# A change to a kernel

A Trainium2 kernel in raw Bass. Each change is traced through the code before it is run; then its result is given, and at the end why.

## The inputs

From the reference program:

~~~python
D_MODEL = 1024
BATCH = 1
SEQ = 512
DEPTH = 2
GRID_W = 64
CTX_LEN = 256
POOL_W = 256
POOL_WINDOWS = (2, 4, 8, 16)
POOL_GROUP = POOL_W // len(POOL_WINDOWS)
CONV_W = 256
CONV_K = 31
DIFF_W = 256
DIFF_HEADS = 4
DIFF_DH = DIFF_W // (2 * DIFF_HEADS)
NA_W = 256
NA_HEADS = 4
NA_DH = NA_W // NA_HEADS
NA_ROWS = 8
NA_COLS = 16
D_MIX = POOL_W + CONV_W + DIFF_W + NA_W
D_FF = 2816
N_MOD = 9
ROPE_BASE = 10000.0
EPS = 1e-6
LN_EPS = 1e-5
Q_BLOCK = 128
NEG_INF = -1e30
OFF_POOL = 0
OFF_CONV = OFF_POOL + POOL_W
OFF_DIFF = OFF_CONV + 2 * CONV_W
OFF_NA = OFF_DIFF + 3 * DIFF_W
D_IN = OFF_NA + 3 * NA_W
kernel_name = "hybrid_parallel_mixer_dit_block"
_drawn_inputs = setup_inputs
def setup_inputs(seed: int = 0) -> dict:
    key = jax.random.key(seed)
    ks = jax.random.split(key, 23)
    nrm = lambda k, shape, s: jax.random.normal(k, shape, jnp.float32) * s
    L, D = DEPTH, D_MODEL
    return {
        'x': nrm(ks[0], (BATCH, SEQ, D), 1.0),
        'c': nrm(ks[1], (BATCH, D), 1.0),
        'ctx': nrm(ks[2], (BATCH, CTX_LEN, D), 1.0),
        'c_ctx': nrm(ks[3], (D,), 1.0),
        'w_mod': nrm(ks[4], (L, D, N_MOD * D), 0.5 * D ** -0.5),
        'b_mod': nrm(ks[5], (L, N_MOD * D), 0.02),
        'g_norm': 1.0 + nrm(ks[6], (L, 3, D), 0.1),
        'ffn_in': nrm(ks[7], (L, 2, D, 2 * D_FF), D ** -0.5),
        'ffn_out': nrm(ks[8], (L, 2, D_FF, D), D_FF ** -0.5),
        'w_in': nrm(ks[9], (L, D, D_IN), D ** -0.5),
        'w_out': nrm(ks[10], (L, D_MIX, D), D_MIX ** -0.5),
        'pool_w': nrm(ks[11], (L, len(POOL_WINDOWS), POOL_GROUP, POOL_GROUP), POOL_GROUP ** -0.5),
        'pool_scale': 1.0 + nrm(ks[12], (L, POOL_W), 0.1),
        'conv_dw': nrm(ks[13], (L, CONV_K, CONV_W), CONV_K ** -0.5),
        'conv_dw_b': nrm(ks[14], (L, CONV_W), 0.02),
        'conv_ln_g': 1.0 + nrm(ks[15], (L, CONV_W), 0.1),
        'conv_ln_b': nrm(ks[16], (L, CONV_W), 0.02),
        'conv_pw': nrm(ks[17], (L, CONV_W, CONV_W), CONV_W ** -0.5),
        'conv_pw_b': nrm(ks[18], (L, CONV_W), 0.02),
        'diff_lambda': nrm(ks[19], (L, 4, DIFF_DH), 0.1),
        'diff_subln_g': 1.0 + nrm(ks[20], (L, 2 * DIFF_DH), 0.1),
        'na_rpb': nrm(ks[21], (L, NA_HEADS, 2 * NA_ROWS - 1, 2 * NA_COLS - 1), 0.1),
        'g_final': 1.0 + nrm(ks[22], (D,), 0.1),
    }
def setup_inputs(seed=0):
    import zlib
    import numpy as np
    out = dict(_drawn_inputs(seed))
    spreads = {}
    factors = {'pool_scale': 2.944,
     'conv_dw_b': 8.0,
     'conv_ln_g': 3.703,
     'conv_ln_b': 23.158,
     'conv_pw_b': 8.0,
     'diff_lambda': 5.851,
     'diff_subln_g': 3.66,
     'na_rpb': 45.157}
    for name, (base, spread) in spreads.items():
        noise = np.random.default_rng([zlib.crc32(name.encode()), seed]).standard_normal(out[name].shape)
        drawn = base * np.exp(spread * noise) if base else spread * noise
        out[name] = jnp.asarray(drawn.astype(out[name].dtype))
    for name, factor in factors.items():
        out[name] = (out[name] * factor).astype(out[name].dtype)
    return out
~~~

## The kernel

This version passes the check below. Parts that the changes do not touch are left out, as marked.

~~~python
import math
import numpy as np
import concourse.bass as bass
from concourse import mybir
F32 = mybir.dt.float32
F32R = mybir.dt.float32r
ALU = mybir.AluOpType
ACT = mybir.ActivationFunctionType
AX_X = mybir.AxisListType.X
P = 128
D = 1024
LAYERS = 2
LAT = 512
CTX = 256
TOK = LAT + CTX
# ... lines 16 to 20 left out
GRID_W = 64
GRID_H = LAT // GRID_W
NA_COLS = 16
RPB_R = 15
# ... lines 25 to 28 left out
WC = W // P
HEADS = 4
DH = 64
DIFF_DH = 32
# ... lines 33 to 38 left out
POOL_U, CONV_A, CONV_G, DIFF_Q, DIFF_K, DIFF_V, NA_Q, NA_K, NA_V = range(0, 18, 2)
Z_UNITS = 18
# ... lines 41 to 59 left out
        self.name, self.layer, self.half, self.group = name, layer, half, group
        self.pairs, self.kc, self.tokens, self.first = pairs, kc, tokens, first
        self.next_kc = 0
        self.after_norm = name == "mix_in" or name == "up" and group == 0
def plan_phases():
    out, unit = [], 0
    def add(name, layer, half, group, pairs, kc, tokens):
# ... lines 67 to 72 left out
    for layer in range(LAYERS):
# ... lines 74 to 102 left out
def attention_steps(with_ctx):
# ... lines 104 to 107 left out
    for h in range(HEADS):
        tiles = [(t, False) for t in range(LAT // P)] + [(t, True) for t in range(CTX // P)] * with_ctx
        out += [("diff", h, (t,), c, n == len(tiles) - 1) for n, (t, c) in enumerate(tiles)]
    return out
def turned_at(steps, k):
    if 2 <= k < len(steps) + 2 and steps[k - 2][0] == "na":
        return k - 2
    if 3 <= k < len(steps) + 3 and steps[k - 3][0] == "diff":
        return k - 3
    return None
# ... lines 118 to 126 left out
def value_jobs(with_ctx):
    jobs, at = [], 0
    for pair in range(HEADS // 2):
        for part in range(na_steps(with_ctx)):
# ... lines 131 to 134 left out
            else:
                jobs.append(("na", pair, part, first, 1 if part == 2 else 2))
    for h in range(HEADS):
        at += LAT // P + with_ctx * (CTX // P)
        jobs.append(("diff", h, 0, at + 3, LAT // P + with_ctx * (CTX // P) if h < HEADS - 1 else 1))
    return jobs
def jobs_by(with_ctx, k):
    return sum(first + n <= k for *_, first, n in value_jobs(with_ctx))
def jobs_before(layer):
# ... lines 144 to 150 stand in the diff
    *(f"mod_first{b}" for b in range(MOD_FIRST)), "qk_hi", "qk_lo", "stacked0", "stacked1", "cond", *(f"x_in{m}" for m in range(DC)), "first_in", "first_pad", "first_square", "first_sum", "first_rows", "first_turn", "first_scale", "first_hi", "mod_quads", "mod_turned", "mod_diagonal", "quadsum",
    "inputs", "mixer_consts", "const_rows",
# ... lines 153 to 155 left out
    "early_done", "updated", "normed0", "normed1", "affine", "y_hi", "y_lo", "scale_ready", "gates_ready",
    "rope_tables", "rope_step", "rope_done", "lam_in", "lam_exp", "lam_step", "lam_ready",
# ... lines 158 to 164 stand in the diff
class Tally:
    def __init__(self, engine, sems):
        self.engine, self.sems, self.n = engine, sems, {}
    def wait(self, name, more=1):
        self.n[name] = self.n.get(name, 0) + more
        self.engine.wait_ge(self.sems[name], self.n[name])
# ... lines 171 to 175 left out
def trunk(nc, xT, cond, w_mod, b_mod, gains, g_final, w_up, w_down, w_in, w_out, pool_w, conv_pw,
          conv_vec, conv_taps, lam_in, subln, rpb, consts, rope, pool_inv, masks, out):
    sems = {name: nc.alloc_semaphore(name) for name in SEMAPHORES}
    cursor = [((nc.sbuf_base + 31) // 32) * 32]
    def place(name, shape, dtype=F32, at=None):
        size = 4 * int(np.prod(shape[1:]))
        at = (at + 31) // 32 * 32 if at is not None else None
        if at is None:
            at = cursor[0]
            cursor[0] = at + (size + 31) // 32 * 32
        return nc.alloc_sbuf_tensor_at(name, shape, dtype, offset=at)
# ... lines 187 to 210 left out
    eps_t = place("eps_t", [P, 2])
    ones_r = place("ones_r", [P, P], F32R)
# ... lines 213 to 221 stand in the diff
    sub_g = place("sub_g", [P, LAYERS])
    lam_rows = place("lam_rows", [P, LAYERS, 4, DIFF_DH])
    lam = place("lam", [P, 8])
    nmax = place("nmax", [P, 8])
    ctx_min = place("ctx_min", [P, 8])
# ... lines 227 to 261 left out
    probs_t = [place(f"probs_t{b}", [P, TOK // P, LAT], at=at) for b, at in enumerate((at_y, at_probs1))]
# ... lines 263 to 271 left out
    bands = [place(f"band{h}", [P, RPB_R - 1, GRID_W], at=at_free + h * 4 * (RPB_R - 1) * GRID_W) for h in range(3)]
# ... lines 273 to 278 left out
    places = [(at_mod, at_mod + chunk, at_h + DIFF_V * chunk, at_h + (DIFF_V + 1) * chunk),
              (at_sq, at_sq + chunk, at_rstd, at_ssq),
              (at_h + DIFF_Q * chunk, at_h + NA_K * chunk, at_h + (NA_K + 1) * chunk, at_h + DIFF_K * chunk)]
    places.append(places[1])
    stacks = [[place(f"stack{h}{i}", [P, TOK], F32R, at=at) for i, at in enumerate(tiles)] for h, tiles in enumerate(places)]
    mixed = [z[:, POOL_U, :], z[:, POOL_U + 1, :], z[:, CONV_A, :], z[:, CONV_G, :],
             z[:, DIFF_V, :], z[:, DIFF_V + 1, :], z[:, NA_Q, :], z[:, NA_Q + 1, :]]
    ps = nc.alloc_psum_tensor("ps", [P, 8 * 512], F32)
# ... lines 287 to 293 stand in the diff
    mod_ps = outs[:, 0:2 * MOD_COLS // QUAD]
    mod_turn = outs[:, 2 * MOD_COLS:4 * MOD_COLS].rearrange("p (t c) -> p t c", t=2)
    first_ps = outs[:, 0:2 * MOD_COLS]
# ... lines 297 to 302 stand in the diff
            return e_sb[:, 2 * (k % 2) + s, :]
        return (e_sb, e_more)[j // 2 % 2][:, 2 * (j % 2) + s, :]
# ... lines 305 to 310 left out
    def of_unit(s, tokens, flat):
        if flat or tokens < TOK:
            return slot[s][:, 0:tokens]
        return slot[s].rearrange("p (b c) -> p b c", b=2)[:, :, 0:EVEN]
# ... lines 315 to 346 left out
    with nc.Block() as block:
        @block.sync
        def _(sp):
            def load(dst, src, name="inputs"):
                sp.dma_start(dst, src).then_inc(sems[name], 16)
# ... lines 352 to 361 left out
            def stack_heads(layer):
                scored = scores_before(layer)
                per_head = diff_scores(layer) // HEADS
                for h in range(HEADS):
# ... lines 366 to 376 left out
                    for s in range(2):
# ... lines 378 to 382 left out
                        for tile, names in ((stacks[h][s], ("q_hi", "q_hi", "q_lo")), (stacks[h][2 + s], ("k_hi", "k_lo", "k_hi"))):
                            for r, name in enumerate(names):
                                src = parts[name]
                                n = nq if name[0] == "q" else TOK
                                sp.dma_start(tile[DIFF_DH * r:DIFF_DH * r + DIFF_DH, 0:n].bitcast(F32), src.bitcast(F32)).then_inc(sems[f"stacked{h % 2}"], 16)
# ... lines 388 to 390 left out
            for m in range(DC):
                load(x[:, m, :], xT[:, m, :], f"x_in{m}")
            for j in range(MOD_FIRST // 2):
                for b in (j, MOD_FIRST // 2 + j):
                    load(mod_start[:, b, :, :], w_mod[b], f"mod_first{b}")
                if j == 0:
                    for s in range(2):
                        fetch(PHASES[0], 0, s, wait=False)
# ... lines 399 to 405 stand in the diff
            load(sub_g[:, :], subln)
            load(lam_rows[:, :, :, :], lam_in.partition_broadcast(P))
# ... lines 408 to 422 left out
        def _(pool):
# ... lines 424 to 446 left out
            def mixer(layer, mods_before):
# ... lines 448 to 460 left out
                def step(instruction):
# ... lines 462 to 465 left out
                for c, inv in enumerate((act_buf, hid_buf)):
                    pool.wait_ge(sems[slot_free[c]], unit_pairs(layer, "mix_in") + POOL_U // 2 + 1)
# ... lines 468 to 482 left out
                    for g, buf in enumerate(halves):
                        rows = slice(DH * g, DH * g + DH)
                        for a, b, at in parts:
                            step(pool.tensor_tensor(inv[rows, a:b], buf[rows, at:at + b - a], inv[rows, a:b], ALU.mult))
                    pool.tensor_tensor(u[:, 0:n_out], inv[:, 0:n_out], u[:, 0:n_out], ALU.subtract).then_inc(sems["pool_d"], 1)
# ... lines 488 to 490 left out
                def load_band(h):
# ... lines 492 to 503 stand in the diff
                def qk_low(n_split, c):
                    pool.wait_ge(sems["qk_hi"], 4 * layer + n_split + 1)
                    w = TOK if c >= WC or layer < LAYERS - 1 else LAT
                    pool.tensor_tensor(qk_lo[:, c, 0:w], z[:, DIFF_Q + c, 0:w], qk_hi[c][:, 0:w].bitcast(F32),
                                       ALU.subtract).then_inc(sems["qk_lo"], 1)
                pool.wait_ge(sems["rope_done"], layer + 1)
                load_band(HEADS - 1)
                steps = attention_steps(layer < LAYERS - 1)
                for k, (kind, h, tiles, ctx, last) in enumerate(steps):
                    if k == 0:
                        t.wait("band_raw", 16 * 2)
# ... lines 515 to 519 left out
                    if k == SPLIT_STEPS[0] + 1:
                        for i, c in enumerate((NA_Q, NA_K)):
                            t.wait("na_hi")
                            w = LAT if c == NA_Q and layer == LAYERS - 1 else TOK
                            pool.tensor_tensor(na_lo[i][:, 0:w], z[:, c + 1, 0:w], na_hi[i][:, 0:w].bitcast(F32),
                                               ALU.subtract).then_inc(sems["na_lo"], 1)
                    keys = slice(LAT, TOK) if ctx else slice(0, TOK)
# ... lines 527 to 531 left out
                    pool.tensor_tensor(probs[:, keys], probs[:, keys], factor, ALU.mult).then_inc(sems["half_scaled"], 1)
                    if kind == "diff":
# ... lines 534 to 536 left out
                        pool.tensor_tensor(first[:, keys], first[:, keys], probs[:, keys], ALU.add).then_inc(sems["probs"], 1)
# ... lines 538 to 554 left out
        def _(act):
            t = Tally(act, sems)
            def split_hi(p, i, s, ahead):
# ... lines 558 to 562 left out
                act.activation(w_hi[s][:, 0:kc, :], raw[s][:, 0:kc, :], ACT.Copy).then_inc(sems["split_hi"], 1)
            def square(src, s, tokens, wait_buffer):
# ... lines 565 to 567 left out
            def root(tokens, half, sums=roots):
                a, b, _ = halves(tokens)[half]
                q = (b - a) // 4
                t.wait("norm_sum")
                act.activation(rquads[half][:, 0:q], sums[half][:, 0:q], ACT.Sqrt, bias=eps_t[:, 0:1], scale=1.0 / D).then_inc(sems["norm_sqrt"], 1)
# ... lines 573 to 597 left out
            def first_copy(j):
# ... lines 599 to 601 left out
                act.activation(first_rows[j % 2][:, :], first_ps, ACT.Copy).then_inc(sems["first_rows"], 1)
# ... lines 603 to 620 left out
            act.activation(cact_pad[:, :, 0:2], cact[:, :, :].rearrange("p t k -> p k t"), ACT.Copy).then_inc(sems["first_pad"], 1)
# ... lines 622 to 629 left out
            first_copy(0)
            for s in range(2):
# ... lines 632 to 639 stand in the diff
                pair0 = p.first // 2
                def body(i, ahead):
                    opening = p.after_norm and isinstance(i, int) and i == 0
# ... lines 643 to 645 left out
                    act.activation(like_unit(act_buf[:, 0:n], n, is_flat(p, i)), of_unit(0, n, is_flat(p, i)), ACT.Silu).then_inc(sems["slot_free0"], 1)
# ... lines 647 to 650 left out
                    act.activation(h_hi[:, i, 0:n], hid_buf[:, 0:n], ACT.Copy).then_inc(sems["hidden_hi"], 1)
# ... lines 652 to 659 left out
            def down(p, mods, squares):
# ... lines 661 to 663 left out
                def body(i, ahead):
                    for s in range(2):
                        split_hi(p, i, s, ahead)
                        if squares:
                            act.wait_ge(sems[slot_free[s]], i + (pair0 + 1))
# ... lines 669 to 678 left out
            def down_last(p, norm):
# ... lines 680 to 686 left out
                def second_square(s):
                    act.wait_ge(sems[slot_free[s]], p.first // 2 + i + 1)
# ... lines 689 to 702 left out
                def after_second(m):
                    if m == 4:
                        q = PHASES[PHASES.index(p) + 1]
                        split_hi(q, 0, 0, q.kc)
                        copy_input(q, 0, 0, LAT, ACT.Copy)
                make_y(*norm, p.tokens, after, after_second if early_units(norm) else None)
                ssq_made[0] += DC
# ... lines 710 to 719 stand in the diff
                def conv_squares():
                    for c in range(WC):
# ... lines 722 to 724 left out
                def conv_root():
                    t.wait("conv_var")
                    act.activation(conv_quad[:, 0:n // 4], outs[:, 0:n // 4], ACT.Sqrt, bias=eps_t[:, 1:2], scale=1.0 / W).then_inc(sems["conv_sqrt"], 1)
                    act.activation(warm[:, 2:3], eps_t[:, 0:1], ACT.Silu)
                def conv_silu():
                    for c in range(WC):
                        t.wait("conv_norm")
                        act.activation(sq[c][:, 0:n], sq[c][:, 0:n], ACT.Silu, bias=cvecs[:, layer, 2, c:c + 1],
                                       scale=cvecs[:, layer, 1, c:c + 1]).then_inc(sems["conv_act"], 1)
                def body(i, tokens, func, ahead):
                    opening = isinstance(i, int) and i == 0
                    last = isinstance(i, int) and i == p.pairs - 1
                    for s in range(2):
# ... lines 738 to 744 left out
                        if not opening:
                            split_hi(p, i, s, ahead)
# ... lines 747 to 753 stand in the diff
                    if b - a == 1:
                        body(a, tokens, func, p.kc if b < p.pairs else p.next_kc)
# ... lines 756 to 758 left out
            def mixer(layer):
# ... lines 760 to 763 left out
                def copy_values(k):
                    act.wait_ge(sems["v_turned"], layer * (TOK // P) + k + 1)
                    act.activation(v_sb[:, k, :], turn[:, 0:512], ACT.Copy).then_inc(sems["v_ready0"], 1)
                def qk_hi_part(c):
                    w = TOK if c >= WC else n
                    act.activation(qk_hi[c][:, 0:w], z[:, DIFF_Q + c, 0:w], ACT.Copy).then_inc(sems["qk_hi"], 1)
                def pool_scale():
                    for c in range(WC):
                        t.wait("pool_mm")
                        act.activation(z[:, POOL_U + c, 0:n], (turn, outs)[c][:, 0:n], ACT.Identity,
                                       scale=cvecs[:, layer, 4, c:c + 1]).then_inc(sems["pool_out"], 1)
# ... lines 775 to 791 left out
                def copy_out(c):
                    act.wait_ge(sems["pv"], jobs_before(layer) + done[c])
                    act.activation(mixed[c][:, 0:n], outs[:, 0:n], ACT.Copy).then_inc(sems["head_out"], 1)
                def exponentials(k, s):
                    kind, h, tiles, ctx, _ = steps[k]
                    keys = slice(LAT, TOK) if ctx else slice(0, TOK)
# ... lines 798 to 803 left out
                    act.activation(probs_of(steps, k, s)[:, keys], slot[s][:, keys], ACT.Exp, bias=nmax[:, e:e + 1],
                                   scale=-1.0 if kind == "na" else 1.0, accum_out=esum[:, e:e + 1]).then_inc(sems["exp"], 1)
                def copy_probs(k, q):
                    kind, h, tiles, ctx, last = steps[turned_at(steps, k)]
                    hn = h % 2
                    t.wait("turned")
                    if jobs_before(layer) + jobs_by(with_ctx, k):
# ... lines 811 to 829 stand in the diff
                            if s == 0:
                                copy_probs(k, turned[2][s])
# ... lines 832 to 841 left out
                    if k == SPLIT_STEPS[0]:
                        act.wait_ge(sems["v_turned"], (layer + 1) * (TOK // P))
# ... lines 844 to 846 left out
                        for i, c in enumerate((NA_Q, NA_K)):
                            w = n if c == NA_Q else TOK
                            act.activation(na_hi[i][:, 0:w], z[:, c + 1, 0:w], ACT.Copy).then_inc(sems["na_hi"], 1)
# ... lines 850 to 854 left out
                    if k == norm_at:
                        t.wait("head_sum")
                        act.activation(hid_buf[:, 0:n], turn[:, 0:n], ACT.Sqrt, bias=eps_t[:, 0:1], scale=1.0 / DH).then_inc(sems["head_sqrt"], 1)
# ... lines 858 to 870 left out
                for n_made, m in enumerate(MIX_ORDER):
# ... lines 872 to 875 left out
                    if n_made == DC - 2:
                        t.wait("head_sum")
                        act.activation(hid_buf[:, 0:n], turn[:, 0:n], ACT.Sqrt, bias=eps_t[:, 0:1], scale=1.0 / DH).then_inc(sems["head_sqrt"], 1)
                    if n_made == DC - 1:
                        t.wait("head_norm", n // CTX)
                    act.activation(y_hi[:, m, 0:n], mixed[m][:, 0:n], ACT.Copy).then_inc(sems["y_hi"], 1)
# ... lines 882 to 896 left out
        def _(dve):
# ... lines 898 to 943 left out
            def invert_root(tokens, half):
                a, b, _ = halves(tokens)[half]
# ... lines 946 to 1054 left out
            def final_half(half):
                a, b, _ = halves(LAT)[half]
# ... lines 1057 to 1060 left out
            def down_last(p, b0, mods, norm):
# ... lines 1062 to 1073 left out
                def add_square(half):
                    lo, hi, _ = parts[half]
# ... lines 1076 to 1115 left out
            def mix_in(p):
# ... lines 1117 to 1122 left out
                def convolve(n):
                    for _ in range(n):
# ... lines 1125 to 1127 left out
                        src = conv_u[:, c, k:k + conv_out]
# ... lines 1129 to 1158 left out
                        dve.tensor_tensor(sq[c][:, 0:n], sq[c][:, 0:n], outs[:, 0:n], ALU.mult).then_inc(sems["conv_norm"], 1)
                def copied(u):
                    dve.wait_ge(sems[slot_free[u % 2]], p.first // 2 + u // 2 + 1)
                for u in range(Z_UNITS):
# ... lines 1163 to 1197 left out
                    if u == 15:
# ... lines 1199 to 1204 left out
                        dve.tensor_reduce(lam[:, 0:2], mod_acc[:, 0, 0:2 * DIFF_DH].rearrange("p (a b) -> p a b", a=2), AX_X,
                                          ALU.add).then_inc(sems["lam_in"], 1)
# ... lines 1207 to 1211 left out
            def mixer(p):
# ... lines 1213 to 1215 left out
                def lam_rest():
                    t.wait("lam_exp")
                    dve.tensor_tensor(lam[:, 4:5], lam[:, 3:4], lam[:, 2:3], ALU.subtract).then_inc(sems["lam_step"], 1)
                    t.wait("lam_step")
                    dve.tensor_scalar(lam[:, 5:6], lam[:, 4:5], -lam_init(layer), None, ALU.add).then_inc(sems["lam_step"], 1)
                    dve.tensor_scalar(lam[:, 6:7], sub_g[:, layer:layer + 1], 1.0 - lam_init(layer), None, ALU.mult).then_inc(sems["lam_step"], 1)
                    t.wait("lam_step", 2)
                def copy_values(k):
                    dve.wait_ge(sems["v_turned"], layer * (TOK // P) + k + 1)
                    dve.tensor_copy(v_sb[:, k, :], turn[:, 512:1024]).then_inc(sems["v_ready1"], 1)
# ... lines 1226 to 1228 left out
                def maxima(k, s):
                    kind, h, tiles, ctx, _ = steps[k]
                    keys = slice(LAT, TOK) if ctx else slice(0, TOK)
                    e = (k % 4) * 2 + s
                    t.wait("scores")
                    if kind == "diff":
                        dve.tensor_reduce(nmax[:, e:e + 1], slot[s][:, keys], AX_X, ALU.max,
                                          negate=True).then_inc(sems["neg_max"], 1)
                    elif ctx:
                        dve.tensor_reduce(nmax[:, e:e + 1], slot[s][:, keys], AX_X, ALU.min).then_inc(sems["neg_max"], 1)
# ... lines 1239 to 1245 stand in the diff
                        dve.tensor_tensor_reduce(slot[s][:, 0:LAT], slot[s][:, 0:LAT], window, 1.0, ctx_min[:, e:e + 1], ALU.add, ALU.min,
                                                 nmax[:, e:e + 1]).then_inc(sems["neg_max"], 1)
# ... lines 1248 to 1261 left out
                def scale_probs(k):
                    kind, h, tiles, ctx, _ = steps[k]
                    keys = slice(LAT, TOK) if ctx else slice(0, TOK)
# ... lines 1265 to 1267 left out
                    ins.then_inc(sems["first_scaled" if kind == "diff" else "probs"], 1)
# ... lines 1269 to 1274 left out
                def copy_second(k):
                    m = turned_at(steps, k)
                    if m is None or steps[m][0] != "na":
                        return
                    kind, h, tiles, ctx, last = steps[m]
                    q = tiles[1]
                    dve.wait_ge(sems["turned"], turned_before(layer) + 2 * (m + 1))
                    if jobs_before(layer) + jobs_by(with_ctx, k):
# ... lines 1283 to 1292 stand in the diff
                    if k == 0:
                        split_lo(p, p.pairs - 1, 1, p.next_kc)
# ... lines 1295 to 1310 left out
                    if 2 <= k < len(steps) + 2:
                        kind, h, tiles, ctx, last = steps[k - 2]
                        if last and kind == "diff" and h == 1:
                            norm_due, norm_at = 4, k + spread + 3
                for m in MIX_ORDER:
# ... lines 1316 to 1320 left out
                    dve.tensor_tensor(y_lo[:, m, 0:n], mixed[m][:, 0:n], y_hi[:, m, 0:n].bitcast(F32), ALU.subtract).then_inc(sems["y_lo"], 1)
                y_made[0] += DC
            t.wait("cond_silu")
            def first_split(s):
                dve.wait_ge(sems["split_hi"], s + 1)
                dve.tensor_tensor(w_lo[s][:, 0:DC, :], raw[s][:, 0:DC, :], w_hi[s][:, 0:DC, :].bitcast(F32), ALU.subtract).then_inc(sems["split_lo"], 1)
            def first_mods(j):
                t.wait("first_turn")
                part = slice(2 * j, 2 * j + 2)
                for tok in range(2):
                    dve.tensor_tensor(mod_vec[:, tok, 0:2 * DC].rearrange("p (w m) -> p w m", w=2)[:, :, part], first_out[j][:, :, :, tok],
                                      mod_bias[:, 0, 0:2 * DC].rearrange("p (w m) -> p w m", w=2)[:, :, part],
                                      ALU.add).then_inc(sems["mod_vec"], 1)
# ... lines 1334 to 1338 left out
            def first_y():
                (a0, b0, _), (a1, b1, _) = halves(TOK)
                def low_parts(m):
                    t.wait("y_hi")
                    dve.scalar_tensor_tensor(y_lo[:, m, a0:b0], normed[m % 4][:, a0:b0], mod_vec[:, 0, m:m + 1],
                                             y_hi[:, m, a0:b0].bitcast(F32), ALU.add, ALU.subtract).then_inc(sems["y_lo"], 1)
                    t.wait("first_hi")
                    dve.scalar_tensor_tensor(y_lo[:, m, a1:b1], normed[m % 4][:, a1:b1], mod_vec[:, 1, m:m + 1],
                                             y_hi[:, m, a1:b1].bitcast(F32), ALU.add, ALU.subtract).then_inc(sems["y_lo"], 1)
# ... lines 1348 to 1368 left out
            t.wait("first_in", 32)
            squares_made[0] += DC
# ... lines 1371 to 1377 stand in the diff
                              ALU.add).then_inc(sems["quadsum"], 1)
            dve.wait_ge(sems["quadsum"], 2)
            dve.tensor_copy(quadsum[:, :, :], mod_turn[:, 0:1, 0:QUAD].to_broadcast([P, P // QUAD, QUAD])).then_inc(sems["quadsum"], 1)
# ... lines 1381 to 1396 left out
        def _(pe):
# ... lines 1398 to 1414 left out
            def norm_reduce(tokens, half):
                a, b, _ = halves(tokens)[half]
# ... lines 1417 to 1423 left out
            def norm_spread(tokens, half):
                a, b, _ = halves(tokens)[half]
# ... lines 1426 to 1450 left out
            def run_last(p, b0, with_mod, rhs_hi, rhs_lo):
                i = p.pairs - 1
                (a0, c0, _), (a1, c1, _) = halves(p.tokens)
                for s in range(2):
                    pe.wait_ge(sems["split_lo"], 2 * i + p.first + s + 1)
                    pe.wait_ge(sems[slot_free[s]], p.first // 2 + i)
# ... lines 1457 to 1487 left out
            def conv_spread(layer):
                t.wait("conv_rstd")
                q = (TOK if layer < LAYERS - 1 else LAT) // 4
                for g in range(4):
                    row, rows = (pick[:, g - 1, :], P) if g else (ones[0:1, :], 1)
                    for a, b in spans(TOK):
                        lo, hi = max(a, q * g), min(b, q * g + q)
# ... lines 1495 to 1506 stand in the diff
                    def unit_ready(s):
                        pe.wait_ge(sems["split_lo"], 2 * i + (p.first + s + 1))
                        if pair0 or not first:
                            pe.wait_ge(sems[slot_free[s]], i + pair0)
                    if first and p is PHASES[0]:
                        for k in range(p.kc):
# ... lines 1513 to 1519 left out
                            if k in (1, 3):
# ... lines 1521 to 1527 stand in the diff
                            for step in range(LAG[half] + p.kc):
                                if half == 0 and step == 3 and pair0:
                                    norm_reduce(p.tokens, 1)
                                if half == 0 and step == 5 and pair0:
                                    norm_spread(p.tokens, 1)
                                for s, k in ((0, step), (1, step - LAG[half])):
# ... lines 1534 to 1563 left out
                    else:
                        for s in range(2):
                            unit_ready(s)
                            for k in range(p.kc):
# ... lines 1568 to 1572 left out
                                if p.name == "mix_in" and isinstance(i, int):
                                    if (i, s, k) == (p.pairs - 2, 1, p.kc - 1):
                                        conv_mean(p.layer)
                                    if (i, s, k) == (p.pairs - 1, 1, 1):
# ... lines 1577 to 1584 stand in the diff
                    parts = [(a, b, False, tokens) for a, b, tokens in z_segments(p.layer)]
                else:
                    parts = [(a, b, with_mod, p.tokens) for a, b, with_mod in segments(p, mods)]
                for a, b, with_mod, tokens in parts:
                    if p.name == "mix_in" and early_units((p.layer, 1)) and a == DIFF_K // 2:
                        pe.wait_ge(sems[ready], made + 2 * DC)
                    if b == p.pairs and (p.name == "mix_out" or p.name == "down" and p.group == 1):
# ... lines 1592 to 1597 left out
            def mixer(layer):
# ... lines 1599 to 1601 left out
                def turn_values():
                    for k in range(TOK // P):
                        if k >= 2:
                            t.wait(("v_ready0", "v_ready1")[k % 2])
                        for c in range(2 * WC):
                            src = z[:, (DIFF_V, DIFF_V + 1, NA_V, NA_V + 1)[c], P * k:P * k + P]
                            mm = pe.transpose(turn[:, 512 * (k % 2) + P * c:512 * (k % 2) + P * c + P], src, ident[:, :])
                        mm.then_inc(sems["v_turned"], 1)
                def pool_products():
                    t.wait("v_ready0")
                    t.wait("v_ready1")
                    t.wait("mixer_weights", 16 * 5)
# ... lines 1614 to 1620 stand in the diff
                def conv_pointwise(m):
                    if m == 0:
# ... lines 1623 to 1631 left out
                def scores(k, s):
                    kind, h, tiles, ctx, _ = steps[k]
                    if k:
                        t.wait("exp")
                    else:
                        pe.wait_ge(sems[slot_free[s]], pairs_done)
# ... lines 1638 to 1673 left out
                def pair_values(pair, part, i, n_iter, piece):
                    a, b, of_ctx = PAIR_PARTS[part]
                    keys = range(LAT // P if of_ctx else 0, TOK // P)
# ... lines 1677 to 1698 left out
                tiles_turned = turned_before(layer)
                def transpose_probs(k, s):
                    kind, h, tiles, ctx, _ = steps[k]
                    if s == 0:
                        t.wait("probs")
                    else:
# ... lines 1705 to 1712 stand in the diff
                    mm.then_inc(sems["turned"], 1)
                for k in range(len(steps) + 4):
                    turned = None if turned_at(steps, k) is None else steps[turned_at(steps, k)]
                    for s in range(2):
                        if k < len(steps):
                            scores(k, s)
                        if turned and s < len(turned[2]):
# ... lines 1720 to 1723 left out
                            transpose_probs(turned_at(steps, k), s)
                            tiles_turned += 1
                        if s == 0:
                            for kind, h, part, first, n_iter in jobs:
# ... lines 1728 to 1744 stand in the diff
                        for a, b in spans(n):
                            mm = pe.matmul(turn[:, a:b], pairsum[:, :], act_buf[:, a:b], start=True, stop=True)
                        mm.then_inc(sems["head_sum"], 1)
                        sqrt_at = k + 1
                    for kind, h, part, first, n_iter in jobs:
                        if first <= k < first + n_iter:
                            if k == first:
                                pe.wait_ge(sems["probs_t"], turned_before(layer) + tiles_of(first - (2 if kind == "na" else 3)))
                                if part == 0 and (kind == "na" or h % 2 == 0):
                                    t.wait("head_out" if kind == "diff" or h else "conv_out")
# ... lines 1755 to 1806 left out
def _constants():
    pairsum = np.kron(np.eye(2), np.ones((DH, DH))).astype(np.float32)
    backward = np.kron(np.eye(2), np.eye(GRID_W)[::-1]).astype(np.float32)
    consts = np.stack([np.eye(P, dtype=np.float32), pairsum, backward])
# ... lines 1811 to 1818 left out
    scale = np.float32(DIFF_DH ** -0.5)
# ... lines 1820 to 1832 left out
def _layout(x, c, ctx, c_ctx, w_mod, b_mod, g_norm, ffn_in, ffn_out, w_in, w_out, pool_w, pool_scale,
            conv_dw, conv_dw_b, conv_ln_g, conv_ln_b, conv_pw, conv_pw_b, diff_lambda, diff_subln_g,
            na_rpb, g_final):
    tokens = np.concatenate([x[0], ctx[0]], 0)
    consts, rope, pool_inv, masks = _constants()
# ... lines 1838 to 1873 left out
~~~

## The check

Each version is built for the chip and then run in the instruction-level simulator with its race detector on. The run must end, and the outputs must be finite and agree with the reference within bounds. A version can fail by a data race, a semaphore race, a deadlock, NaN or inf, wrong values, a read of memory that it has not written, or a refusal by the build. The simulator fills memory that was never written with NaN and refuses most reads of bytes that still belong to an earlier tile. The race detector takes semaphore waits and drains, with what follows from them, as order. Queue order serves between TensorE's matmuls and transposes, except in the row-tile case below; on another engine it does not order a compute instruction's write after an earlier compute instruction's read, whatever the distance. It also counts as data races, when nothing orders them, two engines on one PSUM bank and 32-partition quadrant, reads included; two matmuls from different row tiles of one tiling mode into one bank and quadrant; and two Pool instructions in which different Q7 cores both read or both write the same 16 partitions, the cores being counted from each operand's start partition. A wait on an engine's compute instruction covers its earlier compute instructions. Most reads of SBUF or PSUM bytes last written under another tensor's name are refused, padding included.

## Change 1, to the kernel above

~~~diff
--- before.py
+++ after.py
@@ -144,7 +144,7 @@
     return sum(len(value_jobs(n < LAYERS - 1)) for n in range(layer))
 def z_segments(layer):
     if layer < LAYERS - 1:
-        return [(0, 1, TOK), (1, 2, TOK), (2, 3, TOK), (3, NA_K // 2, TOK), (NA_K // 2, NA_V // 2, TOK), (NA_V // 2, Z_UNITS // 2, TOK)]
+        return [(0, 1, TOK), (1, 2, TOK), (2, 3, TOK), (3, NA_Q // 2, TOK), (NA_Q // 2, NA_K // 2, TOK), (NA_K // 2, NA_V // 2, TOK), (NA_V // 2, Z_UNITS // 2, TOK)]
     return [(0, 1, LAT), (1, 2, LAT), (2, 3, LAT), (3, DIFF_K // 2, LAT), (DIFF_K // 2, NA_Q // 2, TOK),
             (NA_Q // 2, NA_K // 2, LAT), (NA_K // 2, NA_V // 2, TOK), (NA_V // 2, Z_UNITS // 2, TOK)]
 SEMAPHORES = [
@@ -158,7 +158,7 @@
     "zeros", "conv_u", "conv_acc", "conv_mean", "conv_cent", "conv_sq", "conv_var", "conv_sqrt",
     "conv_rstd", "conv_spread", "conv_norm", "conv_act", "conv_pw", "conv_out",
     "pool_step", "pool_tables", "pool_d", "pool_mm", "pool_out", "mixer_weights", "blocks_zero",
-    "v_turned", "v_ready0", "v_ready1", "band_raw", "backward_r", "band_masked", "band_turned", "band_ready", "ctx_min",
+    "v_turned", "v_ready0", "v_ready1", "band_raw", "mask_step", "band_masked", "ctx_min",
     "scores", "neg_max", "exp", "stat", "sums_inverted", "probs", "half_scaled", "first_scaled", "na_hi", "na_lo", "turned", "probs_t", "pv", "head_out",
     "head_sq", "head_sum", "head_sqrt", "head_rstd", "head_norm", "final", "out_stored",
 ]
@@ -213,9 +213,6 @@
     ones = ones_r[:, :].bitcast(F32)
     ident = place("ident", [P, P])
     pairsum = place("pairsum", [P, P])
-    at_backward = cursor[0]
-    backward = place("backward", [P, P])
-    backward_r = place("backward_r", [P, P], F32R, at=at_backward)
     mask = place("mask", [P, 2, GRID_W])
     cvecs = place("cvecs", [P, LAYERS, 5, WC])
     ctaps = place("ctaps", [P, LAYERS, WC, CONV_K])
@@ -287,7 +284,6 @@
     slot = [ps[:, 0:1024], ps[:, 1024:2048]]
     turn = ps[:, 2048:3072]
     outs = ps[:, 3072:4096]
-    band_ps = [space[:, 0:(RPB_R - 1) * GRID_W].rearrange("p (a b) -> p a b", b=GRID_W) for space in (turn, outs, turn, turn)]
     roots = [turn[:, 0:LAT // 4], turn[:, LAT // 4:LAT // 2]]
     first_roots = [roots[0], outs[:, 1024 - LAT // 8:1024]]
     spread = [turn[:, LAT:2 * LAT], turn[:, LAT // 2:LAT]]
@@ -297,6 +293,10 @@
     first_out = [outs[:, 512 + 8 * j:520 + 8 * j].rearrange("p (w c t) -> p w c t", w=2, t=2) for j in range(MOD_FIRST // 2)]
     slot_free = ["slot_free0", "slot_free1"]
     raw_loaded = ["raw_loaded0", "raw_loaded1"]
+    def in_order(step, keys):
+        kind, h, tiles, ctx, _ = step
+        tiles = turn[:, 0:P * keys].rearrange("p (k q) -> p k q", q=P)
+        return tiles[:, :, ::-1] if kind == "na" else tiles
     def probs_of(steps, k, s):
         j = k - sum(step[0] == "na" for step in steps)
         if j < 2:
@@ -399,7 +399,6 @@
             load(gain_f[:, :], g_final)
             load(ident[:, :], consts[0])
             load(pairsum[:, :], consts[1])
-            load(backward[:, :], consts[2])
             load(mask[:, :, :], masks)
             load(cvecs[:, :, :, :], conv_vec)
             load(ctaps[:, :, :, :], conv_taps)
@@ -492,12 +491,17 @@
                     for s in range(2):
                         first = RPB_PAD + ((layer * HEADS + h) * RPB_R + 1 - s) * RPB_C + RPB_C // 2 - (GRID_W - 1)
                         src = bass.AP(rpb.tensor, first, [[1, GRID_W], [RPB_C, RPB_R - 1], [1, GRID_W]])
-                        pool.dma_start(bands[h][GRID_W * s:GRID_W * s + GRID_W, :, :], src).then_inc(sems["band_raw"], 16)
+                        at = GRID_W * (1 - s)
+                        pool.dma_start(bands[h][at:at + GRID_W, :, :], src).then_inc(sems["band_raw"], 16)
                 def mask_band(h):
-                    m = mask[:, 1:2, :].to_broadcast([P, RPB_R - 1, GRID_W])
-                    pool.tensor_tensor(bands[h][:, :, :], bands[h][:, :, :], m, ALU.add).then_inc(sems["band_masked"], 1)
+                    m = mask[:, 0:1, :].to_broadcast([P, RPB_R - 1, GRID_W])
+                    pool.tensor_tensor(bands[h][:, :, :], m, bands[h][:, :, :], ALU.subtract).then_inc(sems["band_masked"], 1)
                 for h in range(HEADS - 1):
                     load_band(h)
+                if layer == 0:
+                    for minus in (mask[:, 1, :], mask[:, 0, :]):
+                        pool.tensor_tensor(mask[:, 0, :], minus, mask[:, 1, :], ALU.subtract).then_inc(sems["mask_step"], 1)
+                        t.wait("mask_step")
                 t.wait("band_raw", 16 * 2 * (HEADS - 1))
                 for h in range(HEADS - 1):
                     mask_band(h)
@@ -632,8 +636,7 @@
                 act.wait_ge(sems[raw_loaded[s]], 16)
                 act.activation(w_hi[s][:, 0:DC, :], raw[s][:, 0:DC, :], ACT.Copy).then_inc(sems["split_hi"], 1)
             first_y()
-            t.wait("inputs", 16 * 9)
-            act.activation(backward_r[:, :], backward[:, :], ACT.Copy).then_inc(sems["backward_r"], 1)
+            t.wait("inputs", 16 * 8)
             def up(p, mods):
                 n = p.tokens
                 h0 = hidden[0]
@@ -710,10 +713,13 @@
             def copy_input(p, i, s, tokens, func):
                 act.wait_ge(sems["unit_done"], 2 * i + (p.first + s + 1))
                 unit = z[:, bass.ds(2 * i + s, 1), 0:tokens].rearrange("p u t -> p (u t)")
+                if isinstance(i, int) and i == NA_Q // 2:
+                    src = of_unit(s, tokens, False)
+                    src = src.rearrange("p b (k q) -> p b k q", q=P) if tokens == TOK else src.rearrange("p (b k q) -> p b k q", b=2, q=P)
+                    dst = unit.rearrange("p (b k q) -> p b k q", b=2, q=P)
+                    act.activation(dst[:, :, :, ::-1], src, func).then_inc(sems[slot_free[s]], 1)
+                    return
                 act.activation(like_unit(unit, tokens, is_flat(p, i)), of_unit(s, tokens, is_flat(p, i)), func).then_inc(sems[slot_free[s]], 1)
-            def keep_band(layer, h):
-                act.wait_ge(sems["band_turned"], HEADS * layer + h + 1)
-                act.activation(bands[h][:, :, :], band_ps[h], ACT.Copy, scale=-1.0).then_inc(sems["band_ready"], 1)
             def mix_in(p):
                 layer = p.layer
                 n = TOK if layer < LAYERS - 1 else LAT
@@ -747,7 +753,6 @@
                         if isinstance(i, int) and i == p.pairs - 2 and s == 1:
                             conv_squares()
                         if last and s == 0:
-                            keep_band(p.layer, 0)
                             conv_silu()
                 for a, b, tokens in z_segments(p.layer):
                     func = ACT.Sigmoid if a == CONV_G // 2 else ACT.Copy
@@ -811,19 +816,15 @@
                         act.wait_ge(sems["pv"], jobs_before(layer) + jobs_by(with_ctx, k))
                     if ctx:
                         act.activation(ctx_probs[hn][:, :, P * q:P * q + P],
-                                       turn[:, 0:2 * P].rearrange("p (k q) -> p k q", q=P), ACT.Copy).then_inc(sems["probs_t"], 1)
+                                       in_order(steps[turned_at(steps, k)], 2), ACT.Copy).then_inc(sems["probs_t"], 1)
                     else:
                         act.activation(probs_t[hn][:, :, P * q:P * q + P],
-                                       turn[:, 0:TOK].rearrange("p (k q) -> p k q", q=P), ACT.Copy).then_inc(sems["probs_t"], 1)
+                                       in_order(steps[turned_at(steps, k)], TOK // P), ACT.Copy).then_inc(sems["probs_t"], 1)
                 for k in range(len(steps) + 4):
                     turned = None if turned_at(steps, k) is None else steps[turned_at(steps, k)]
                     for s in range(2):
                         if k < len(steps):
                             exponentials(k, s)
-                        if k == 0 and s == 0:
-                            keep_band(layer, 1)
-                        if s == 1 and k in (2, 3):
-                            keep_band(layer, k)
                         if s == 0 and conv_at < k <= conv_at + 2:
                             conv_bias(k - conv_at - 1)
                         if turned and s < len(turned[2]):
@@ -1239,7 +1240,7 @@
                     else:
                         dve.tensor_reduce(ctx_min[:, e:e + 1], slot[s][:, LAT:TOK], AX_X, ALU.min).then_inc(sems["ctx_min"], 1)
                         if tiles[s] == 0:
-                            dve.wait_ge(sems["band_ready"], HEADS * layer + h + 1)
+                            dve.wait_ge(sems["band_masked"], HEADS * layer + h + 1)
                         t.wait("ctx_min")
                         j = GRID_H - 2 - 2 * tiles[s]
                         window = bands[h][:, j:j + GRID_H, :].rearrange("p a b -> p (a b)")
@@ -1283,10 +1284,10 @@
                         dve.wait_ge(sems["pv"], jobs_before(layer) + jobs_by(with_ctx, k))
                     if ctx:
                         dve.tensor_copy(ctx_probs[h % 2][:, :, P * q:P * q + P],
-                                        turn[:, 0:2 * P].rearrange("p (k q) -> p k q", q=P)).then_inc(sems["probs_t"], 1)
+                                        in_order(steps[m], 2)).then_inc(sems["probs_t"], 1)
                     else:
                         dve.tensor_copy(probs_t[h % 2][:, :, P * q:P * q + P],
-                                        turn[:, 0:TOK].rearrange("p (k q) -> p k q", q=P)).then_inc(sems["probs_t"], 1)
+                                        in_order(steps[m], TOK // P)).then_inc(sems["probs_t"], 1)
                 for k in range(len(steps) + 4):
                     if k < len(steps):
                         maxima(k, 0)
@@ -1371,7 +1372,7 @@
             invert_root(TOK, 0)
             invert_root(TOK, 1)
             first_y()
-            dve.wait_ge(sems["inputs"], 16 * 9)
+            dve.wait_ge(sems["inputs"], 16 * 8)
             blocks = ident[:, :].rearrange("p (a q) -> p a q", q=QUAD)
             dve.tensor_reduce(quad_of[:, :], blocks, AX_X, ALU.add).then_inc(sems["quadsum"], 1)
             dve.tensor_reduce(mod_turn[:, 0, 0:QUAD], ident[:, :].rearrange("p (a q) -> p q a", q=QUAD), AX_X,
@@ -1495,12 +1496,6 @@
                         if lo < hi:
                             mm = pe.matmul(outs[:, lo:hi], row, conv_quad[0:rows, lo - q * g:hi - q * g], start=True, stop=True)
                 mm.then_inc(sems["conv_spread"], 1)
-            def turn_band(layer, h):
-                pe.wait_ge(sems["band_masked"], HEADS * layer + h + 1)
-                pe.wait_ge(sems["backward_r"], 1)
-                for a, b in ((0, 8), (8, RPB_R - 1)):
-                    mm = pe.matmul(band_ps[h][:, a:b, :], backward_r[:, :].bitcast(F32), bands[h][:, a:b, :], start=True, stop=True)
-                mm.then_inc(sems["band_turned"], 1)
             def run(p, b0, mods, rhs_hi, rhs_lo, ready, made):
                 pair0 = p.first // 2
                 def body(i, first, with_mod, tokens):
@@ -1521,7 +1516,7 @@
                                 first_mods(2 + k // 2)
                             if k in (2, 4):
                                 first_turn(1 + k // 2)
-                        t.wait("inputs", 16 * 9)
+                        t.wait("inputs", 16 * 8)
                     elif first and p.after_norm:
                         parts = [h for h in halves(p.tokens) if h[1] <= tokens]
                         for half, (a, b, _) in enumerate(parts):
@@ -1577,8 +1572,6 @@
                                         conv_variance(p.layer)
                                     if (i, s, k) == (p.pairs - 1, 1, 5):
                                         conv_spread(p.layer)
-                                    if (i, s, k) == (p.pairs - 1, 1, 3):
-                                        turn_band(p.layer, 0)
                     if with_mod:
                         mod_reduce(b0 + i)
                 if p.name == "mix_in":
@@ -1614,7 +1607,7 @@
                     for c in range(WC):
                         t.wait("pool_d")
                         if c:
-                            pe.wait_ge(sems["band_ready"], HEADS * layer + 2)
+                            t.wait("conv_norm", WC)
                         for a, b in spans(n):
                             mm = pe.matmul((turn, outs)[c][:, a:b], pool_sb[:, c, :], z[:, POOL_U + c, a:b], start=True, stop=True)
                         mm.then_inc(sems["pool_mm"], 1)
@@ -1705,8 +1698,6 @@
                         pe.wait_ge(sems["half_scaled"], scores_before(layer) // 2 + k + 1)
                     if tiles_turned:
                         pe.wait_ge(sems["probs_t"], tiles_turned)
-                    if s == 0 and k in (1, 2):
-                        pe.wait_ge(sems["band_ready"], HEADS * layer + k + 2)
                     probs = probs_of(steps, k, s)
                     for n_key, key in enumerate(range(LAT // P if ctx else 0, TOK // P)):
                         mm = pe.transpose(turn[:, P * n_key:P * n_key + P], probs[:, P * key:P * key + P], ident[:, :])
@@ -1728,17 +1719,11 @@
                                 if first < k < first + n_iter:
                                     (pair_values if kind == "na" else head_values)(h, part, k - first, n_iter, 0)
                     if k == 0:
-                        t.wait("conv_norm", WC)
-                        turn_band(layer, 1)
-                        pe.wait_ge(sems["band_ready"], HEADS * layer + 1)
                         turn_values()
                     if k == 1:
                         pool_products()
                     if k in (conv_at, conv_at + 1):
                         conv_pointwise(k - conv_at)
-                    if k in (2, 3):
-                        pe.wait_ge(sems["probs_t"], tiles_turned)
-                        turn_band(layer, k)
                     if k == norm_at:
                         t.wait("head_sq")
                         pe.wait_ge(sems["probs_t"], tiles_turned)
~~~

### Trace

1. Hunks in order.
 - `z_segments(0)`: (3,7) becomes (3,6),(6,7).
 - Semaphores: `backward_r`, `band_turned`, `band_ready` go; `mask_step` is added.
 - `backward`/`backward_r` (512 B of SBUF) and `band_ps` (views of `turn`, `outs`) go.
 - `in_order`: a view of `turn`, reversed in q for "na".
 - SP: `load(backward)` goes.
 - Pool: band halves swap partitions; `mask[:, 0]` is rebuilt; `mask_band` subtracts.
 - ACT: the inputs wait becomes 16*8; `copy_input` reverses NA_Q; all `keep_band` calls go; `copy_probs` reads `in_order`.
 - DVE: waits `band_masked`, `copy_second` reads `in_order`, inputs 16*8.
 - PE: `turn_band` and its waits go; `conv_norm` moves to `pool_products`; inputs 16*8.

2. Inputs count. Loads with the default name: gain_f, ident, pairsum, mask, cvecs, ctaps, sub_g, lam_rows. That is 8, or 128 in the semaphore; with `backward` it was 9. ACT, DVE and PE now wait for 128. A wait for 144 in an omitted line would hang, but none is printed. Pool reads `mask` behind `pool.wait_ge(sems[slot_free[c]], ...)`, which counts ACT copies of mix_in made after ACT's own inputs wait, so the load is ordered before Pool.

3. Mask arithmetic. Layer 0, first trip: `mask0 = mask1 - mask1 = 0`, inc to 1, wait 1. Second trip: `mask0 = mask0 - mask1 = -mask1`, inc to 2, wait 2. Then `bands = mask0 - bands = -(mask1 + band)`. The old path formed `band + mask1`, permuted rows and scaled by -1.0: the same value, with the same rounding. A non-finite mask would give NaN in `mask1 - mask1`, but such a mask would already have met 0*inf in the old permutation matmul. Both operands start at partition 0, so each Q7 core stays on its own partitions, and the waits order the writes anyway. Layer 1 reuses the result. No printed line reads `mask[:, 0]` otherwise.

4. Does the row placement match the new query order? Old: query half s, column r, had its raw row at p' = 63 - r, and `backward` = kron(I2, reversed I64) took it to 64s + r. New: a 128-block is reversed, so query 64s + r sits on partition 127 - 64s - r = 64(1-s) + (63-r). `at = GRID_W * (1 - s)` puts raw row 63-r exactly there. Example: s=0, r=0 gives partition 127, raw row 63 at base 64. s=1, r=63 gives partition 0, raw row 0 at base 0. The window `j = GRID_H - 2 - 2 * tiles[s]` depends on the tile only, and the s-dependent row offset moves with the half.
 The mask was added to raw rows before the turn. After the swap each half meets the other half's mask rows. Both halves cover the same 64 columns and all 8 grid rows lie in `NA_ROWS` = 8, so the mask depends on column alone; its constructor is left out.

5. NA_Q copy. NA_Q = 12, so i = 6; the new segment has b - a = 1 and `body(a, ...)` passes the integer 6. Without the split, i would be a loop value and the test would miss. Layer 1 already has (6,7) with LAT.
 Layer 0: `of_unit` gives [P,2,384] at bank stride 512; src becomes [P,2,3,128], dst 768 = 2*3*128.
 Layer 1: `slot[s][:, 0:512]` gives [P,2,2,128]; dst 512 likewise. Shapes agree. Four dims with the partition fit the 4-D tensor layout the Trainium skill's SBUF page gives for an operand.
 A flat unit would break the layer 0 case. The body of `is_flat` is left out; the visible `halves` route serves the opening unit only (`elif first and p.after_norm`), and unit 6 is not one.
 Is a step of -1 legal? Steps are signed: the VectorE page names step ±1 for its packed mode. Whether the builder's slicing takes `::-1` is not printed.

6. Who consumes z NA_Q? Scores read it by 128-token tiles; `na_hi`/`na_lo` copy it position by position. Keys and values stay in order. Row statistics (`nmax`, `ctx_min`, `esum`) are per partition, so they move with the rows. Rope belongs to the diff chunks as `qk_hi` covers DIFF_Q and DIFF_K. Context tiles in layer 0 are blocks 4 and 5, also reversed.
 After transposition, `turn[key, k, q']` has q' = 127 - q; `in_order` reads it backwards for "na" only, on both copying engines and in the ctx branch too. `probs_t` is thus in natural order, and diff steps keep the plain view.

7. `band_masked` as DVE's wait. Pool increments heads 0,1,2 to 1..3 before the attention steps; head 3 is loaded after `rope_done`, waited for at k == 0, and masked next (lines left out). DVE waits 4*layer + h + 1: 1..4, then 5..8. All increments come from Pool in head order and each covers its earlier ones. The bytes are written by the DMA and by Pool under the band's own name, so no foreign-name read.
 Layer 1's DMA into the bands follows Pool's `slot_free` wait for that layer's mix_in, which lies behind layer 0's attention.

8. `turn` without `turn_band(0)`. At k = 0 `scores(0, s)` waits `slot_free[s]` to `pairs_done` for both s, so all z copies exist before `turn_values`. Earlier `turn` readers: the norm users preceded y. Old `turn_band(0)` wrote `turn` at step (last, 1, 3) with only band waits. Then `conv_spread` waits `conv_rstd`, covering DVE's earlier reads. The former wait at `turn_values` was for ACT's band read, which is gone.

9. `outs` at k = 1. `conv_spread` writes `outs`; DVE reads it in the `conv_norm` products, WC = 2 increments. `pool_products` with c = 1 does `t.wait("conv_norm", WC)` before writing `outs`; c = 0 writes `turn`, behind both v_ready waits. WC = 2, so the Tally advances 2 per layer: 2, then 4, as before. The first value job into `outs` opens on `conv_out`, later than this. DVE reaches `conv_norm` without needing k = 1 of PE, so no cycle.

10. Transposes at k = 2, 3, 4. The dropped `band_ready` waits guarded turned steps 1 and 2 against ACT's reads of bands 2 and 3 in `turn`. Those reads are gone. Step 0 never had such a wait, so its order against `pool_scale`'s read of `turn` came from elsewhere (lines 1720 to 1723 are left out). Each following transpose waits `probs_t` to `tiles_turned`: 1, 2, 3 in layer 0. The removed `probs_t` wait at k = 2, 3 is repeated by the next transpose; the conv and head work keeps its own waits.

11. Loop split on other engines. Segment (3,6) is a three-trip loop; PE and ACT both take it from `z_segments`, while DVE unrolls over `Z_UNITS`. Special integers p.pairs-2 = 7 and p.pairs-1 = 8 are still single segments. `CONV_G // 2` = 2 keeps Sigmoid. SBUF only shrinks, by a multiple of 32.

12. Weighing. No printed line yields a fault. The riskiest new access is the reversed NA_Q copy together with its undoing; `at = GRID_W * (1 - s)` and `tiles[:, :, ::-1]` close it. Remaining doubts, in order: an omitted inputs wait, builder support for negative slices, and a hidden use of `mask[:, 0]`. The forecast is that the version passes.

Verdict before the run: it passes the check (chance of passing: 82 in 100).

### Result

The version passed the check.

## Why change 1 passed

A near version deadlocked:

~~~text
DeadlockException: Deadlock detected!
simulate(): machine quiescent with 10 timeline(s) still parked — deadlock:
  The program has branches, so an instruction said to be still to come may never run.
  Core 0: DVE is stuck at I-3813 (TensorReduce, kernel.py:1377): inputs (Sem133) is 128 and must be >= 144. Everything found on this core that adds to it has run; SP I-182 (DMACopy, kernel.py:351) is the last in program order.
  Core 0: PE is stuck at I-8677 (EventSemaphore, just before kernel.py:1406): split_lo (Sem139) is 2 and must be >= 3. DVE I-3818 (TensorTensor, kernel.py:906) would add 1, but comes 3 instructions after I-3813, where DVE is stuck; 143 more instructions would add to it.
[cut]
~~~

From that version to this one:

~~~diff
--- before.py
+++ after.py
@@ -1373,5 +1373,5 @@
             invert_root(TOK, 1)
             first_y()
-            dve.wait_ge(sems["inputs"], 16 * 9)
+            dve.wait_ge(sems["inputs"], 16 * 8)
             blocks = ident[:, :].rearrange("p (a q) -> p a q", q=QUAD)
             dve.tensor_reduce(quad_of[:, :], blocks, AX_X, ALU.add).then_inc(sems["quadsum"], 1)
~~~

The place that could most easily break is the count on `inputs`. The change deletes `load(backward[:, :], consts[2])`, and each default-name `load` adds 16 through `.then_inc(sems[name], 16)`. Eight such loads remain: gain_f, ident, pairsum, mask, cvecs, ctaps, sub_g and lam_rows, so the semaphore ends at 8 × 16 = 128. ACT, DVE and PE must each wait for 128, and `dve.wait_ge(sems["inputs"], 16 * 8)` keeps DVE right.

The near version differs in that line alone: `16 * 9`, which is 144. Its message says DVE is stuck at TensorReduce I-3813 because `inputs` "is 128 and must be >= 144", with every instruction that adds to it already run. PE is a consequence: it needs `split_lo` at 3, and DVE I-3818 stands behind the stuck I-3813. The rule comes from the code and the message: a wait above the sum of all increments never ends.

The reversed query order also holds. `at = GRID_W * (1 - s)` puts raw row 63 - r on partition 127 - 64s - r, where the copy with `::-1` puts query 64s + r, and `tiles[:, :, ::-1]` restores the order for "na". No version lacking one of these was shown, so wrong values there are not run.

On a chip. No chip run of this version is shown, and a pass in the simulator leaves that open.

The trace in hindsight. The forecast was right. Step 2 decided the count: eight loads, 128, and its remark that a wait for 144 would hang is what the near version's message shows. Steps 4 to 6 carried the values. 

The pass settles the doubts about an omitted `inputs` wait, the negative slice in the builder and a hidden use of `mask[:, 0]`, as far as the simulator goes.

Left-out lines: step 4 took the mask to depend on the column alone, step 5 took unit 6 as not flat, step 7 assumed head 3's masking, and step 10 left to unseen lines how step 0's transposes are ordered against `pool_scale`.

To carry over. When a change removes a load that increments a shared semaphore, recount the remaining increments and check the wait on every engine against that sum; one engine left at the old count stalls for ever and holds up those that depend on it.
